# A change to a kernel

A Trainium2 kernel in raw Bass. Each change is traced through the code before it is run; then its result is given, and at the end why.

## The inputs

From the reference program:

~~~python
D_MODEL = 1024
BATCH = 1
SEQ = 512
DEPTH = 2
N_META = 16
BLOCK = 128
A_HEADS = 8
A_HEAD_DIM = 64
IDX_HEADS = 8
IDX_DIM = 64
TOPK_MAX = 256
N_BUCKETS = 32
MAX_DISTANCE = 128
B_HEADS = 4
B_QK_DIM = 128
B_V_DIM = 256
ROPE_BASE = 10000.0
C_HEADS = 16
C_HEAD_DIM = 64
D_FF = 2816
CONV_WIDTH = 3
EPS = 1e-6
A_Q = A_HEADS * A_HEAD_DIM
A_IQ = IDX_HEADS * IDX_DIM
B_QK = B_HEADS * B_QK_DIM
B_V = B_HEADS * B_V_DIM
EVEN_SPLITS = [A_Q, A_Q, A_Q, A_IQ, IDX_DIM, IDX_HEADS, B_QK, B_QK, B_V, B_V]
EVEN_IN = sum(EVEN_SPLITS)
EVEN_OUT = A_Q + B_V
C_W = C_HEADS * C_HEAD_DIM
ODD_IN = 3 * C_W
DEPTH_2 = 1
HEAD_DIM = 64
FOX_HEADS = 4
FOX_W = FOX_HEADS * HEAD_DIM
CONV_W = 256
CONV_K = 3
MLSTM_HEADS = 4
MLSTM_W = MLSTM_HEADS * HEAD_DIM
MLSTM_CHUNK = 64
SWA_Q_HEADS = 8
SWA_KV_HEADS = 2
SWA_W = SWA_Q_HEADS * HEAD_DIM
SWA_KV_W = SWA_KV_HEADS * HEAD_DIM
WINDOW = 128
Q_BLOCK = 128
REL_BUCKETS = 32
REL_MAX_DIST = 128
N_BRANCH = 4
IN_COLS = sum(SPLIT_SIZES)
def setup_inputs(seed=0):
    out = dict(first_inputs(seed))
    for name, value in second_inputs(seed + 1).items():
        if name != "x":
            out[name + "_2"] = value
    return out
def setup_inputs(seed=0):
    import zlib
    import numpy as np
    out = dict(_drawn_inputs(seed))
    spreads = {}
    factors = {'ffn_conv_b': 5.952,
     'fox_q_gain_2': 6.751,
     'fox_k_gain_2': 8.0,
     'mlstm_i_bias_2': 200.0,
     'mlstm_h_gain_2': 3.963,
     'swa_q_gain_2': 8.0,
     'swa_k_gain_2': 8.0,
     'swa_sinks_2': 171.665,
     'rel_bias_2': 2.968}
    for name, (base, spread) in spreads.items():
        noise = np.random.default_rng([zlib.crc32(name.encode()), seed]).standard_normal(out[name].shape)
        drawn = base * np.exp(spread * noise) if base else spread * noise
        out[name] = __import__('jax').numpy.asarray(drawn.astype(out[name].dtype))
    for name, factor in factors.items():
        out[name] = (out[name] * factor).astype(out[name].dtype)
    return out
~~~

## The kernel

This version passes the check below. Parts that the changes do not touch are left out, as marked.

~~~python
from contextlib import ExitStack, contextmanager
import numpy as np
import concourse.bass as bass
from concourse import mybir
F32 = mybir.dt.float32
F32R = mybir.dt.float32r
ALU = mybir.AluOpType
ACT = mybir.ActivationFunctionType
AX_X = mybir.AxisListType.X
P = 128
D = 1024
KB = D // P
META = 16
# ... lines 14 to 18 left out
T2 = SEQ
# ... lines 20 to 45 left out
        self.sem, self.made, self.read = sem, Count(), {}
    def by(self, ins, k=1):
        ins.then_inc(self.sem, k)
        self.made.step(k)
    def reader(self, who):
        return self.read.setdefault(who, Count())
    def take(self, eng, who, k=1):
        eng.wait_ge(self.sem, self.reader(who).step(k))
    def last(self, eng):
        eng.wait_ge(self.sem, self.made.value())
# ... lines 56 to 61 left out
def make_plan():
    plan, at = {}, 0
# ... lines 64 to 73 left out
    for l in range(3):
# ... lines 75 to 84 left out
        for c, (_, n) in enumerate(CHUNKS):
# ... lines 86 to 94 left out
    at = 0
# ... lines 96 to 103 left out
CONSTS = {"ident": (0, 128), "ones": (128, 128), "causal": (256, 512), "causalT": (768, 128)}
NCONST = 896
EXTRA = {}
def lay_extra():
# ... lines 108 to 114 stand in the diff
NEXTRA = lay_extra()
KEYTILE = [(s, min(P, T1 - P * s)) for s in range(5)]
PIECES = [(4, 512, 528), (3, 384, 528), (2, 256, 528), (1, 128, 528), (0, 264, 528), (0, 0, 264)]
TILE_AT = [0, 528, 928, 1200, 1344]
TRI = 1360
def program(nc, xT, w_all, params, consts, extra, sinks, relb1, relb2, scratch, out):
    ctx = ExitStack()
    with ctx:
        def sb(name, shape, dt=F32):
            return ctx.enter_context(nc.sbuf_tensor(name, shape, dt))
        def sem(name):
            return ctx.enter_context(nc.semaphore(name))
        def signal(name):
            return Signal(sem(name))
        ps = ctx.enter_context(nc.psum_tensor("ps", [P, 8, 512], F32))
# ... lines 130 to 145 left out
        with nc.sbuf_tensor("Yf", [P, 2 * YW], F32) as Yf:
# ... lines 147 to 153 left out
        ARENA = 17040
        with nc.sbuf_tensor("arena_r", [P, ARENA], F32R) as arena_r:
            pass
        arena = sb("arena", [P, ARENA])
        def param(name, c=0, rows=P):
            a = PARAMS[name][0] + c
            return par[0:rows, a:a + 1]
# ... lines 161 to 163 left out
        ident, ones, causal, causalT = (const(n) for n in ("ident", "ones", "causal", "causalT"))
        class Cut:
            def __init__(self, at=0, arena=arena):
                self.at, self.arena = at, arena
                self.end = 2 * YW if arena is Yf else ARENA
            def __call__(self, words, rows=P, **dims):
                v = self.arena[0:rows, self.at:self.at + words]
                self.at += words
# ... lines 172 to 187 left out
        y_ready = signal("y_ready")
        sq_made, sq_used, rms_sum, rms_std = (signal(n) for n in ("sq_made", "sq_used", "rms_sum", "rms_std"))
        n_hi = signal("n_hi")
# ... lines 191 to 196 stand in the diff
            "hn_sq", "hn_sum", "hn_std", "hn_done", "v_made", "v_copied", "tb_copied", "tb_lo", "idx_dup",
            "idx_dup_read", "p_scores", "p_lo", "p_logits", "p_exp", "p_scaled", "p_turned", "p_copied", "p_av",
            "p_hi", "row_log", "row_scan", "bc_made", "bc_copied", "m_w", "m_wd", "m_s", "m_a", "m_o", "m_ss",
            "m_std", "mg_sum", "mg_hi", "memset_done", "stage_dve", "o_used", "row_done", "gain_both", "rs_first",
# ... lines 201 to 207 stand in the diff
        block = ctx.enter_context(nc.Block())
        @contextmanager
        def loop(eng, trips, counts):
# ... lines 211 to 231 left out
        def pe_first(pe, units, T, before=None, both=False):
            js, ns = unit(*units[3])
            xh, xl = normed(T)
            for group in [(k, units[:3]) for k in range(KB)] + [(k, units[3:]) for k in range(KB)]:
# ... lines 236 to 238 left out
                for stage, b in group[1]:
# ... lines 240 to 246 left out
                    for part, (w, x) in enumerate(((wh, xh), (wh, xl), (wl, xh))):
                        for h, (c0, c1) in enumerate(spans(T, b)):
                            mm = pe.matmul(ps[:, 2 * j + h, 0:c1 - c0], w[:, j, k, :], moving(x, k, c0, c1),
                                           start=(k == 0 and part == 0), stop=(k == KB - 1 and part == 2))
# ... lines 251 to 261 left out
        def three_products(pe, bank, j, k, x, blk, first, last, T=T1):
            for part, (w, x_) in enumerate(((wh, x[0]), (wh, x[1]), (wl, x[0]))):
                for h, (c0, c1) in enumerate(halves(T)):
                    mm = pe.matmul(ps[:, bank + h, 0:c1 - c0], w[:, j, k, :], moving(x_, blk, c0, c1),
                                   start=(first and part == 0), stop=(last and part == 2))
            return mm
        def woven_group(pe, u, k, bank, before, x=None, last=KB - 1, T=T1):
# ... lines 269 to 275 left out
        def woven_evac(v, u, bank, dst, scale=1.0):
            v.wait_ge(unit_done[u % 4], u // 4 + 1)
            o, src, r = cols(dst, T1), ps[:, bank:bank + 2, 0:264], cols(rs_view(T1), T1)
# ... lines 279 to 287 left out
        def pe_units(pe, stage, T, src=None, blocks=tuple(range(KB)), groups=None, only=None, start=0, ready=None):
            sh, sl = src if src else normed(T)
            def body(i):
                for b in (range(stage.units) if only is None else only):
# ... lines 292 to 295 left out
                    gs = groups(b) if groups else [(0, (sh, sl), list(enumerate(blocks)))]
                    for bank, (sh_, sl_), ks in gs:
                        for at, (k, blk) in enumerate(ks):
                            if ready is not None and b == 0:
                                pe.wait_ge(y_ready.sem, ready + k + 1)
                            for part, (w, x) in enumerate(((wh, sh_), (wh, sl_), (wl, sh_))):
                                for h, (c0, c1) in enumerate(spans(T, b)):
                                    mm = pe.matmul(ps[:, 2 * j + h + bank, 0:c1 - c0], w[:, j, k, :],
                                                   moving(x, blk, c0, c1), start=(at == 0 and part == 0),
                                                   stop=(at == len(ks) - 1 and part == 2))
# ... lines 306 to 311 left out
        def rs_view(T):
            return Yf[:, KB * T1:KB * T1 + T] if T != T2 else arena[:, ARENA - T2:ARENA]
        def evac_units(v, stage, T, dst, scale=1.0, only=None):
            r = cols(rs_view(T), T)
            for b in (range(stage.units) if only is None else only):
                j, n = unit(stage, b)
                v.wait_ge(unit_done[j], n)
                o = cols(dst[:, b, :], T)
# ... lines 320 to 325 left out
        def evac_trip(v, stage, i, dst, n):
            for b in range(n):
                j, k = unit(stage, b, i)
                v.wait_ge(unit_done[j], k)
                v.tensor_tensor(dst[:, b], acc(j, T2), rs_view(T2), ALU.mult).then_inc(acc_free[j], 1)
        def split_hi(act, j, landed):
            act.wait_ge(raw_landed[j // 2], landed)
            act.activation(wh[:, j], raw[:, j // 2, :, P * (j % 2):P * (j % 2) + P], ACT.Copy).then_inc(hi_split, 1)
# ... lines 334 to 341 left out
        def evac_act(act, stage, T, dst, func, only=None):
            for b in (range(stage.units) if only is None else only):
# ... lines 344 to 346 left out
                sig["gate_act"].by(act.activation(dst[:, b, :], dst[:, b, :], func))
# ... lines 348 to 357 left out
        YBLK = {T: (lambda part, T=T: part[:, 0:(KB if T == T1 else 10) * T].rearrange("p (b t) -> p b t", t=T))
# ... lines 359 to 365 left out
        def rsqrt(act, done, dst, src, bias, scale):
            acts.by(act.activation(dst, src, ACT.Ln, bias=bias, scale=scale))
            acts.last(act)
            done.by(act.activation(dst, dst, ACT.Exp, scale=-0.5))
        def norm_pe(pe, T, j, both):
            views = norm_views(T, both)
            sq_used.take(pe, "pe", KB)
            for h, (c0, c1) in enumerate(halves(T)):
                mm = pe.matmul(ps[:, 2 * j + h, 0:c1 - c0], ones, views[1][:, c0:c1], start=True, stop=True)
            if both:
                mm = pe.matmul(ps[:, 2 * j + 1, :], ones, views[3], start=True, stop=True)
            rms_sum.by(mm)
        def norm_act(act, stage, T, off, gain, first, then=None, both=False):
# ... lines 379 to 381 left out
            for b in range(KB):
# ... lines 383 to 394 left out
                n_hi.by(act.activation(normed(T)[0][:, b], norm_cols(x, T), ACT.Copy, scale=param(gain, b)))
# ... lines 396 to 419 left out
        def norm_dve(v, stage, T, off, gain, first, both=False):
            views = norm_views(T, both)
            xh, xl = normed(T)
            for b in range(KB + 1):
                if b < KB and stage is not None:
                    residual_unit(v, stage, T, off, b // 4, b % 4)
                if b:
                    c = b - 1
                    n_hi.take(v, "dve")
                    h_ready.by(v.scalar_tensor_tensor(out=xl[:, c], in0=norm_cols(X[:, c, off:off + T], T),
                                                      scalar=param(gain, c), in1=xh[:, c].bitcast(F32),
                                                      op0=ALU.mult, op1=ALU.subtract))
# ... lines 432 to 458 left out
        def ffn_act(act, l):
# ... lines 460 to 462 left out
            for c, (m0, n) in enumerate(CHUNKS):
# ... lines 464 to 467 left out
                with loop(act, n // 2, counts) as i:
# ... lines 469 to 476 left out
                    for mm in range(2):
                        j, k = unit(st, 2 + mm, i)
                        act.wait_ge(acc_free[j], k)
                        sig["prod_hi"].by(act.activation(
                            YBLK[TU](Yh)[:, bass.ds(i * 2 + mm, 1), :].rearrange("p a n -> p (a n)"), t[:, mm],
                            ACT.Copy))
# ... lines 483 to 487 left out
        def ffn_dve(v, l, off):
# ... lines 489 to 493 left out
            for c, (m0, n) in enumerate(CHUNKS):
# ... lines 495 to 502 left out
                with loop(v, n // 2, counts) as i:
# ... lines 504 to 531 left out
                    for mm in range(2):
# ... lines 533 to 536 left out
                        y_ready.by(v.tensor_tensor(YBLK[TU](Yl)[:, yb, :].rearrange("p a n -> p (a n)"), t[:, mm],
                                                   YBLK[TU](Yh)[:, yb, :].rearrange("p a n -> p (a n)").bitcast(F32),
                                                   ALU.subtract))
# ... lines 540 to 542 left out
        def ffn_pe(pe, l):
            T, TU = FFN_T[l]
            pe_first(pe, [(PLAN[f"ffn{l}_up0"], b) for b in range(4)], T)
            for c, (m0, n) in enumerate(CHUNKS):
# ... lines 547 to 550 left out
        def turn_pe(pe, jobs, between=None, base=6, first=0):
            for n, (parts, _) in enumerate(jobs, first):
# ... lines 553 to 555 left out
                for src, col, *at in parts:
# ... lines 557 to 561 left out
        def flip_over(pe, dst, src, at=0):
            p, f = src.shape
            if f == P and p == P:
                return pe.transpose(dst, src, ident)
            return pe.matmul(dst, src, ident[at:at + p, at:at + p], start=True, stop=True)
# ... lines 567 to 571 left out
        def centred_copy(act, d, job, q, base):
            for rows, _, dst in job[1]:
                for hh in range(2):
                    src, x = ps[0:rows, base + q, 256 * hh:256 * hh + 256], dst[:, 256 * hh:256 * hh + 256]
# ... lines 576 to 651 left out
        def pairs_views(cut, tail, width=T1):
            L, PT = cut(4 * width, a=2, h=2), cut(2 * 640, h=2)
            D, small = tail(4 * P, a=2, h=2), tail(20)
# ... lines 655 to 797 left out
        def dsa_cases(d):
            cases = []
            for i, (q0, q1) in enumerate(QTILE):
                R, K = q1 - q0, P * i + META
                for b in range(4):
# ... lines 803 to 827 left out
                    rows = P if i else META
# ... lines 829 to 903 left out
        def dsa_act(act):
# ... lines 905 to 907 left out
            act.dma_start(d["cap"], extra[:, a:a + P]).then_inc(tables_landed.sem, 16)
# ... lines 909 to 931 left out
        def dsa_dve(v):
# ... lines 933 to 958 left out
            dst = [(d["vT"], 1.0), (d["q"], 64 ** -0.5), (d["k"], 1.0)]
            for tick in range(TICKS):
                if tick == 4:
                    tables_split(v, d["tables"]["hank"], *d["TBhl"])
                    v.wait_ge(tables_landed.sem, 16)
# ... lines 964 to 1123 left out
        def ret_first_pe(pe):
# ... lines 1125 to 1127 left out
            for n in range(4):
                for k in range(KB if n < 3 else 0):
                    woven_group(pe, u + n + 1, k, G0_BANK[n + 1], u + n - 1)
                if n == 0:
                    pe.wait_ge(tables_landed.sem, RET_TABLES[0])
# ... lines 1133 to 1136 left out
        def ret_pe(pe, g, fill):
# ... lines 1138 to 1156 left out
            if g:
                pe.wait_ge(tables_landed.sem, RET_TABLES[1])
# ... lines 1159 to 1205 left out
        def ret_first_act(act):
            d = ret_views()
            for name, dst, n in (("cos", d["cos"], T1), ("sin", d["sin"], T1), ("rot", d["rot"], P),
                                 ("decay", d["decay"].rearrange("p b t -> p (b t)"), 2 * T1)):
                a = EXTRA[name][0]
                act.dma_start(dst, extra[:, a:a + n]).then_inc(tables_landed.sem, 16)
            evac_act(act, PLAN["b_g0"], T1, d["G"], ACT.Silu)
        def ret_act(act, g, fill):
            d = ret_views()
            act.preload_act_table_set("natural_log_exp_and_others")
            if g:
                act.wait_ge(sig["ret_a"].sem, 12)
                a = EXTRA["decay"][0] + 2 * T1
                act.dma_start(d["decay"].rearrange("p b t -> p (b t)"), extra[:, a:a + 2 * T1])\
                   .then_inc(tables_landed.sem, 16)
# ... lines 1221 to 1267 left out
        def ret_lo(v, d, g, hh):
            for b in range(2):
                i = ret_block(g, 2 * hh + b)
                v.wait_ge(sig["ret_hi"].sem, 4 * g + 2 * hh + b + 1)
                sig["ret_lo"].by(v.tensor_tensor(YBLK[T1](Yl)[:, i], d["t"][:, b], YBLK[T1](Yh)[:, i].bitcast(F32),
                                                 ALU.subtract))
        def ret_first_dve(v):
            d = ret_views()
            for n in range(4):
                woven_evac(v, PLAN["b_g0"].first + n, G0_BANK[n], d["G"][:, n, :])
                if n == 0:
                    v.wait_ge(tables_landed.sem, RET_TABLES[0])
                rot_dve(v, d, 0, n, ROT_BANK[n])
        def ret_dve(v, g, fill):
# ... lines 1282 to 1289 left out
            if g:
                v.wait_ge(tables_landed.sem, RET_TABLES[1])
# ... lines 1292 to 1350 left out
        def stick_views():
# ... lines 1352 to 1360 left out
            return dict(V=V, start=start, vT=vT, keep=keep, rest=rest, AT=AT, AX=AX)
        def by_head(ap, x, at=0):
            w = STEP_WIDTH[x]
            return ap[:, at:at + 2 * w].rearrange("p (h n) -> p h n", h=2)
        def o_sums(rows, c0, c1):
            return ps[rows, A_BANK, 508 + c0:508 + c1] if c1 <= LEAD else ps[rows, A_BANK + 1, c0 - LEAD:c1 - LEAD]
# ... lines 1367 to 1403 left out
        def stick_turn(pe, d, m):
# ... lines 1405 to 1412 left out
            for slot, at in enumerate(STEP_SLOTS[x]):
# ... lines 1414 to 1416 left out
        def stick_av(pe, d, m):
# ... lines 1418 to 1421 left out
            for t, tiles in STEP_AV[x]:
                c0, c1 = (0, LEAD) if t < 0 else (LEAD + P * t, LEAD + P * t + P)
                for i, (s, slot) in enumerate(tiles):
# ... lines 1425 to 1477 left out
        def stick_act(act):
            d = stick_views()
            split_after(act, PLAN["c_v"], range(8))
            a, w = EXTRA["stickstart"]
            act.dma_start(d["start"], extra[:, a:a + w]).then_inc(tables_landed.sem, 16)
# ... lines 1483 to 1486 left out
            for n in range(STEPS + 2):
# ... lines 1488 to 1500 left out
                if x == 1 and n >= 4:
                    act.wait_ge(sig["o_used"].sem, n - 1)
                    sig["oT_hi"].by(act.activation(rest_cols(Yh, b - 1), o_sums(slice(0, P), LEAD, T3), ACT.Copy))
                if x == 2 and n < STEPS:
                    act.wait_ge(sig["o_used"].sem, n - 1)
                    sig["lead_hi"].by(act.activation(lead_cols(Yh, b), o_sums(slice(0, P), 0, LEAD), ACT.Copy))
                if 0 <= n - 1 < STEPS:
# ... lines 1508 to 1512 left out
                    if e:
                        act.activation(d["AX"][:, 0:e], ps[:, A_BANK, 0:e], ACT.Copy)
                    sig["a_copied"].by(act.activation(d["AT"], ps[:, bank:bank + 2, :], ACT.Copy))
# ... lines 1516 to 1522 left out
        def stick_dve(v):
# ... lines 1524 to 1530 left out
            for x, w in enumerate(STEP_WIDTH):
# ... lines 1532 to 1534 left out
            v.wait_ge(tables_landed.sem, 16 + 80 + 16)
            for n in range(STEPS + 2):
# ... lines 1537 to 1546 left out
                if x == 1 and n >= 4:
                    v.wait_ge(sig["oT_hi"].sem, b)
                    sig["oT_lo"].by(v.tensor_tensor(rest_cols(Yl, b - 1), o_sums(slice(0, P), LEAD, T3),
                                                    rest_cols(Yh, b - 1).bitcast(F32), ALU.subtract))
                if x == 2 and n < STEPS:
                    v.wait_ge(sig["lead_hi"].sem, b + 1)
                    sig["lead_lo"].by(v.tensor_tensor(lead_cols(Yl, b), o_sums(slice(0, P), 0, LEAD),
                                                      lead_cols(Yh, b).bitcast(F32), ALU.subtract))
# ... lines 1555 to 1557 left out
        WOVEN = PLAN["woven"].first
# ... lines 1559 to 1567 left out
        def fill_dve(v, u, k):
            if k == KB - 1:
                dst, scale = fill_outs()[u - WOVEN]
                v.wait_ge(unit_done[u % 4], u // 4 + 1)
                src = ps[:, fill_bank(u), :]
                if scale == 1.0:
                    ins = v.tensor_tensor(dst, src, rs_view(T2), ALU.mult)
                else:
                    ins = v.scalar_tensor_tensor(out=dst, in0=src, scalar=scale, in1=rs_view(T2), op0=ALU.mult,
                                                 op1=ALU.mult)
                ins.then_inc(acc_free[u % 4], 1)
        def fill_outs():
            d = b2_views()
            outs = [(d["mo"][:, b], 1.0) for b in range(2)] + [(d["sv"], 1.0)]
            outs += [(d["m_vT"][:, b], 1.0) for b in range(2)] + [(d["m_q"][:, b], 64 ** -0.5) for b in range(2)]
# ... lines 1583 to 1596 stand in the diff
            wide = lambda word0, n: at(word0, n * T2, a=n)
            blocks = lambda *places: [at(word0, T2) for word0 in places]
            return dict(
                consts, rows=at(0, T2, rows=68), M=at(512, T2, rows=4), u=at(1024, T2, rows=4),
                f_V=at(3072, 1024, t=4), NC=at(4096, 2048, h=4), f_L=at(6144, 2048, a=2, h=2),
                f_PT=at(8192, 1024, h=2), f_D=at(9216, 512, a=2, h=2), z=at(9728, T2, rows=68),
                l=at(10240, T2, rows=64), one=at(10752, T2, rows=64), f_sq=wide(6144, 2), f_rs=wide(7168, 2),
# ... lines 1604 to 1613 left out
                hi=Cut(2560, arena_r)(8 * T2, b=8), lo=Cut(6656, arena_r)(8 * T2, b=8))
# ... lines 1615 to 1618 left out
        def hn_sum(pe, n, sq, ring, bank):
# ... lines 1620 to 1622 left out
            sig["hn_sum"].by(pe.matmul(ps[:, bank + n % 2, :], b2_views()["blockones"], sq[:, n % ring], start=True,
# ... lines 1624 to 1630 left out
                  e / 64)
        def hn_apply(v, n, x, gain, rs, ring):
            v.wait_ge(sig["hn_std"].sem, hn_base[ring] + n + 1)
            sig["hn_done"].by(v.scalar_tensor_tensor(out=x, in0=x, scalar=gain, in1=rs[:, n % ring], op0=ALU.mult,
# ... lines 1635 to 1641 stand in the diff
        def fox_cases(d):
            cases = []
            for t in range(4):
                for b in range(2):
# ... lines 1646 to 1656 left out
                    cases.append(dict(
                        R=P, K=K, scores=scores, src=[ps[:, hh, 0:K] for hh in range(2)],
                        add=[d["NC"][:, 2 * b + hh, 0:K] for hh in range(2)], tiles=tiles,
                        copies=[(d["f_PT"][:, :, 0:K], ps[:, T_BANK:T_BANK + 2, 0:K])],
                        yh=YBLK[T2](Yh)[:, b, q0:q0 + P], yl=YBLK[T2](Yl)[:, b, q0:q0 + P], sink=None))
# ... lines 1662 to 1670 stand in the diff
        def fox_pe(pe, fill):
            d = b2_views()
            pe_first(pe, [(PLAN[n], b) for n in ("f_v", "f_q") for b in range(2)], T2, both=True)
            for n in ("f_k", "f_small"):
# ... lines 1675 to 1677 left out
            pe.wait_ge(tables_landed.sem, TB1 + 16 * len(CONSTS2) + 16)
            turn_pe(pe, v_jobs(d["f_vT"], d["f_V"], T2, 2), lambda n: fill(1))
            for n in range(4):
                hn_sum(pe, n, d["f_sq"], 2, 0)
                fill(2)
            sig["row_scan"].take(pe, "pe")
            sig["u_made"].by(pe.matmul(ps[0:4, 2, :], d["selu"], d["rows"], start=True, stop=True))
# ... lines 1685 to 1691 stand in the diff
            turned_all(pe, "pe")
            pairs_pe(pe, fox_cases(d), fox_pairs(d), DSA_STEPS, fox_fill(fill))
        def fox_act(act, fill):
            d = b2_views()
            for n in ("f_v", "f_q", "f_k"):
                split_after(act, PLAN[n], range(2))
# ... lines 1698 to 1704 stand in the diff
            act.activation(d["ident_r"], ident, ACT.Copy)
            act.activation(d["causal_r"], causal[:, 384:512], ACT.Copy)
            j, n = unit(PLAN["f_small"], 0)
            act.wait_ge(acc_free[j], n)
            split_hi(act, j, (n + 1) * 16)
            bias = par[64:68, PARAMS["rowbias"][0]:PARAMS["rowbias"][0] + 1]
            sig["row_bias"].by(act.activation(d["rows"][64:68], d["z"][64:68], ACT.Identity, bias=bias))
# ... lines 1712 to 1717 left out
            sig["row_log"].by(act.activation(d["l"], d["l"], ACT.Ln, bias=1.0))
            fill(8)
            turn_copy(act, "act", v_jobs(d["f_vT"], d["f_V"], T2, 2))
            items = fox_items(d)
# ... lines 1722 to 1739 stand in the diff
                if n == 6 and part:
                    sig["mo_den"].take(act, "act")
                    acts.by(act.activation(d["mo"], d["mo"], ACT.Ln))
# ... lines 1743 to 1745 left out
        def fox_dve(v, fill):
# ... lines 1747 to 1757 left out
            dve.by(v.scalar_tensor_tensor(out=d["l"], in0=d["z"][0:64], scalar=0.0, in1=d["l"], op0=ALU.min,
                                          op1=ALU.subtract))
            dve.last(v)
            sig["row_bias"].take(v, "dve")
            sig["row_scan"].by(v.tensor_tensor_scan(d["rows"][0:64], d["one"], d["l"], 0.0, ALU.mult, ALU.add))
# ... lines 1763 to 1775 stand in the diff
                if n == 4:
                    sig["mo_exp"].take(v, "dve")
                    sig["mo_den"].by(v.tensor_scalar(d["mo"], d["mo"], CAP, 1.0, ALU.min, ALU.add))
            pairs_dve(v, fox_cases(d), fox_pairs(d), DSA_STEPS, fox_fill(fill), between)
        MP = [(b, s) for b in range(2) for s in range(4)]
        def mlstm_turns(d):
            rows = [(d["u"][:, P * t:P * t + P], 4 * t) for t in range(4)]
            return [(rows, [(P, (0, 16), d["ue"])])] + v_jobs(d["m_vT"], d["m_V"], T2, 2)
# ... lines 1784 to 1792 left out
        def mlstm_av(pe, d, n):
# ... lines 1794 to 1797 left out
            for bank in (O_AT, O_AT + 1):
                for hh in range(2):
                    w = d["m_V"][:, s, P * b + 64 * hh:P * b + 64 * hh + 64] if bank == O_AT else ones[:, 0:64]
                    mm = pe.matmul(ps[64 * hh:64 * hh + 64, bank, P * s:T2], w, d["AT"][:, n % 2, hh, 0:T2 - P * s],
                                   start=(s == 0), stop=(s == 3), skip_group_check=True)
            sig["m_o"].by(mm)
        def mlstm_sum(pe, d, b):
            pe.wait_ge(sig["m_sq"].sem, b + 1)
            sig["m_ss"].by(pe.matmul(ps[:, O_AT + 1, :], d["blockones"], d["sq"], start=True, stop=True))
# ... lines 1807 to 1820 stand in the diff
            for n in range(9):
                if n < 8:
                    mlstm_z(pe, d, n)
                    fill(4)
# ... lines 1825 to 1834 left out
        def mlstm_w(act, d, n):
# ... lines 1836 to 1839 left out
            for hh in range(2):
                h = 2 * b + hh
                ins = act.activation(d["W"][:, n % 2, hh, 0:T2 - P * s], d["NC"][:, h, P * s:T2], ACT.Exp,
                                     bias=d["ue"][:, 4 * s + h:4 * s + h + 1])
# ... lines 1844 to 1854 left out
        def mlstm_hi(act, d, b):
            act.wait_ge(sig["m_y"].sem, b + 1)
            sig["m_hi"].by(act.activation(YBLK[T2](Yh)[:, 4 + b], d["h"], ACT.Copy))
        def swa_items(d):
            return d["s_q"] + [d["s_k"]]
        def mlstm_act(act, fill):
            d = b2_views()
            sig["bc_made"].take(act, "act")
            sig["bc_copied"].by(act.activation(d["NC"], ps[:, 0:4, :], ACT.Copy))
# ... lines 1864 to 1870 left out
            sig["sink_neg"].last(act)
# ... lines 1872 to 1920 left out
        def mlstm_lo(v, d, b):
            v.wait_ge(sig["m_hi"].sem, b + 1)
            sig["m_lo"].by(v.tensor_tensor(YBLK[T2](Yl)[:, 4 + b], d["h"], YBLK[T2](Yh)[:, 4 + b].bitcast(F32),
                                           ALU.subtract))
        def mlstm_dve(v, fill):
            d = b2_views()
            v.wait_ge(tables_landed.sem, TB1 + 16 * len(CONSTS2) + 16)
            sig["sink_neg"].by(v.tensor_scalar(d["sink"], d["sink"], -1.0, None, ALU.mult))
            sig["sink_neg"].last(v)
# ... lines 1930 to 1949 left out
        def swa_cases(d):
            cases = []
            for b in range(4):
                for t in range(4):
# ... lines 1954 to 1963 left out
                    cases.append(dict(
                        R=P, K=K, scores=scores, src=[ps[:, hh, 0:K] for hh in range(2)],
                        add=[d["TB"][:, b + 4 * hh, 0:K][:, ::-1] for hh in range(2)], tiles=tiles,
                        copies=[(d["s_PT"][:, :, 0:K], ps[:, T_BANK:T_BANK + 2, 0:K])], sink=[d["sink"][:, b + 4 * hh:b + 4 * hh + 1] for hh in range(2)],
                        yh=YBLK[T2](Yh)[:, 6 + b, q0:q0 + P], yl=YBLK[T2](Yl)[:, 6 + b, q0:q0 + P]))
            return cases
        def swa_pairs(d):
            return dict(L=d["s_L"], PT=d["s_PT"], D=d["s_D"], **pairs_small(d["small"]))
# ... lines 1972 to 1974 left out
        def swa_fill(fill, last=None):
            def work(n, part):
                if n < SWA_STEPS:
                    fill((3, 0)[part])
                elif last is not None and part and n < SWA_STEPS + 2:
# ... lines 1980 to 1993 left out
        def swa_act(act, fill):
# ... lines 1995 to 2004 left out
            def between(n, part):
                more(n, part)
                if n in (6, 11) and part:
                    b = n // 6 - (n == 6)
                    sig["cv_tmp"].take(act, "act")
                    sig["cv_hi"].by(act.activation(YBLK[T2](Yh)[:, 2 + b], d["cc"][:, b], ACT.Copy))
# ... lines 2011 to 2027 left out
        def conv_lo(v, d, b):
            sig["cv_hi"].take(v, "dve")
            lo = YBLK[T2](Yl)[:, 2 + b]
            sig["cv_lo"].by(v.tensor_tensor(lo, d["cc"][:, b], YBLK[T2](Yh)[:, 2 + b].bitcast(F32), ALU.subtract))
# ... lines 2032 to 2051 left out
        def merge_first(pe, i):
# ... lines 2053 to 2060 left out
            for at, (k, blk) in enumerate(ks):
# ... lines 2062 to 2086 left out
        def merge_act(act):
            d = b2_views()
            for i in range(4):
# ... lines 2090 to 2098 left out
                for mm in range(2):
                    sig["mg_sum"].take(act, "act")
                    sig["mg_hi"].by(act.activation(d["hi"][:, 2 * i + mm], d["MG"][:, mm], ACT.Copy))
        def merge_dve(v):
            d = b2_views()
            t, MG = d["t"], d["MG"]
            for i in range(4):
# ... lines 2106 to 2113 left out
                for mm in range(2):
                    for a, (b, bank) in enumerate(((mm, 0), (mm, 1), (2 + mm, 0), (2 + mm, 1))):
# ... lines 2116 to 2132 left out
                for mm in range(2):
                    sig["mg_hi"].take(v, "dve")
                    y_ready.by(v.tensor_tensor(d["lo"][:, 2 * i + mm], MG[:, mm], d["hi"][:, 2 * i + mm].bitcast(F32),
                                               ALU.subtract))
                y_ready.last(v)
        @block.sync
        def _(sp):
# ... lines 2140 to 2149 left out
            sp.dma_start(cst[:, :], consts).then_inc(cst_landed, 16)
# ... lines 2151 to 2166 left out
        def _(pool):
            pool.memset(eps[:, 0:1], EPS).then_inc(pool_zero, 1)
            pool.memset(eps[:, 1:2], 64 * EPS).then_inc(pool_zero, 1)
            def split_lo(i):
                for j in range(4):
                    pool.wait_ge(hi_split, i * 4 + (j + 1))
                    pool.tensor_tensor(wl[:, j], raw[:, j // 2, :, P * (j % 2):P * (j % 2) + P],
                                       wh[:, j].bitcast(F32), ALU.subtract).then_inc(split_ready[j], 1)
# ... lines 2175 to 2247 left out
def bucket(n):
# ... lines 2249 to 2251 left out
    return np.where(n < 16, n, np.minimum(large, 31))
def const_arrays():
    c = np.zeros((P, NCONST), np.float32)
    e = np.zeros((P, NEXTRA), np.float32)
    p, f = np.arange(P)[:, None], np.arange(P)[None, :]
    def put(a, table, name, v):
        at = table[name][0]
        a[:v.shape[0], at:at + v.shape[1]] = v
    put(c, CONSTS, "ident", (p == f).astype(np.float32))
    put(c, CONSTS, "ones", np.ones((P, P), np.float32))
    put(c, CONSTS, "causal", np.concatenate([np.zeros((P, 384)), np.where(f > p, NEG, 0.0)], 1))
    put(c, CONSTS, "causalT", np.where(p > f, NEG, 0.0))
    put(e, EXTRA, "cap", np.where(f <= p, CAP, -CAP))
    put(e, EXTRA, "blockones", (p // 64 == f // 64).astype(np.float32))
    begin = np.where(np.arange(T1)[None, :] == P - p, 1.0, 0.0)
    lead = np.where(np.arange(META)[None, :] == np.maximum(LEAD - p, 0), 1.0, 0.0)
    put(e, EXTRA, "stickstart", np.concatenate([begin, lead], 1))
    put(e, EXTRA, "rot", np.where(p == f + 64, -1.0, 0.0) + np.where(p + 64 == f, 1.0, 0.0))
    half = 64
    inv = (1.0 / (np.float32(10000.0) ** (np.arange(half, dtype=np.float32) / half))).astype(np.float32)
    ang = (np.arange(T1, dtype=np.float32)[:, None] * inv[None, :]).astype(np.float64).T
    put(e, EXTRA, "cos", np.concatenate([np.cos(ang)] * 2, 0))
    put(e, EXTRA, "sin", np.concatenate([np.sin(ang)] * 2, 0))
    diff = np.arange(T1)[None, :] - p
# ... lines 2276 to 2286 stand in the diff
    b = np.arange(32)[:, None]
    hot = (bucket(dist)[None, :] == b) & (np.arange(384) < 383)[None, :]
    back = np.append(np.arange(382, -1, -1), 383)
    put(e, EXTRA, "onehot1", (hot.astype(np.float32) - (b == 31))[:, back])
    valid = ((dist >= 0) & (dist < 128))[None, :]
    put(e, EXTRA, "onehot2", np.concatenate([hot & valid, ~valid], 0).astype(np.float32)[:, back])
    return c, e
def lay_weights(a):
    wide = np.zeros((UNITS, P, KB, P), np.float32)
    at = [0]
    def put(cols_):
        k = -(-cols_.shape[0] // P)
        wide[at[0], :, 0:k, 0:cols_.shape[1]] = cols_.reshape(k, P, cols_.shape[1]).transpose(1, 0, 2)
        at[0] += 1
    def many(w, c0, n):
        for m in range(n):
            put(w[:, c0 + P * m:c0 + P * m + P])
# ... lines 2304 to 2312 left out
    put(w[:, 2048:2120])
# ... lines 2314 to 2327 left out
    small = np.zeros((D, 68), np.float32)
    small[:, 0:4], small[:, 32:36], small[:, 64:68] = w[:, 768:772], w[:, 2312:2316], w[:, 2308:2312]
    put(small)
    many(w, 2316, 2), many(w, 3212, 1), many(w, 2052, 2), many(w, 1540, 2), many(w, 1796, 2)
    order = np.concatenate([np.arange(64) + 64 * h for b in range(4) for h in (b, b + 4)])
    many(w[:, 2572:3084][:, order], 0, 4), many(w, 3084, 1)
    many(w, 772, 2), many(w, 1284, 2), many(w, 1028, 2)
    first = np.concatenate([a["w_fox_out_2"][0], a["w_conv_out_2"][0]], 0)
    second = np.concatenate([a["w_mlstm_out_2"][0], a["w_swa_out_2"][0][order]], 0)
# ... lines 2337 to 2345 left out
def lay_small(a):
    par = np.zeros((P, NPARAM), np.float32)
    def put(name, v):
        at = PARAMS[name][0]
        par[:v.shape[0], at:at + v.shape[1]] = v
    blocks = lambda v: v.reshape(-1, P).T
    put("g_mix0", blocks(a["norm_mix"][0])), put("g_mix1", blocks(a["norm_mix"][1]))
    put("g_ffn0", blocks(a["norm_ffn"][0])), put("g_ffn1", blocks(a["norm_ffn"][1]))
    put("g_final", blocks(a["norm_final"])), put("g_attn", blocks(a["attn_norm_2"][0]))
    put("g_ffn2", blocks(a["ffn_norm_2"][0])), put("gn", blocks(a["even_gn_gain"][0]))
    for l in range(2):
        w = np.concatenate([a["ffn_conv_w"][l], a["ffn_conv_b"][l][None]], 0)
        put(f"conv{l}", w.reshape(4, FB, P).transpose(2, 1, 0).reshape(P, 4 * FB))
    put("conv2", a["conv_w_2"][0].reshape(3, 2, P).transpose(2, 1, 0).reshape(P, 6))
    for name, src in (("fq", "fox_q_gain_2"), ("fk", "fox_k_gain_2"), ("sq", "swa_q_gain_2"), ("sk", "swa_k_gain_2")):
        put(name, np.concatenate([a[src][0]] * 2)[:, None])
    put("mh", blocks(a["mlstm_h_gain_2"][0]))
    rows = np.zeros((68, 1), np.float32)
    rows[0:4, 0], rows[32:36, 0], rows[64:68, 0] = a["fox_f_bias_2"][0], a["mlstm_f_bias_2"][0], a["mlstm_i_bias_2"][0]
    put("rowbias", rows)
    return par
def kernel(**inputs):
# ... lines 2368 to 2370 left out
    consts, extra = const_arrays()
    arrays = {
        "xT": np.ascontiguousarray(np.concatenate([a["meta_tokens"], a["x"][0]], 0).T),
        "w_all": lay_weights(a), "params": lay_small(a), "consts": consts, "extra": extra,
# ... lines 2375 to 2382 left out
    program(nc, h["xT"], h["w_all"], h["params"], h["consts"], h["extra"], h["sinks"], h["relb1"], h["relb2"], scratch,
# ... lines 2384 to 2386 left out
~~~

## The check

Each version is built for the chip and then run in the instruction-level simulator with its race detector on. The run must end, and the outputs must be finite and agree with the reference within bounds. A version can fail by a data race, a semaphore race, a deadlock, NaN or inf, wrong values, a read of memory that it has not written, or a refusal by the build. The simulator fills memory that was never written with NaN and refuses most reads of bytes that still belong to an earlier tile.

## Change 1, to the kernel above

~~~diff
--- before.py
+++ after.py
@@ -108,7 +108,7 @@
     at = 0
     for name, cols in (("cap", 128), ("blockones", 128), ("stickstart", 544), ("rot", 128),
                        ("cos", 528), ("sin", 528), ("decay", 4 * 528), ("selneg", 512), ("onehot1", 384),
-                       ("onehot2", 384), ("sele1", 256), ("sele2", 256), ("selu", 4)):
+                       ("onehot2", 384), ("sele", 256), ("selu", 4)):
         EXTRA[name] = (at, cols)
         at += cols
     return at
@@ -191,6 +191,7 @@
         tables_landed = signal("tables_landed")
         out_stored = sem("out_stored")
         b_landed, v_written = sem("b_landed"), sem("v_written")
+        parts_packed = sem("parts_packed")
         sig = {n: signal(n) for n in (
             "g_conv", "g_silu", "prod_hi", "cv_tmp", "cv_hi", "cv_lo", "idx", "idx_relu", "idx_added", "z_made",
             "e_made", "oT_hi", "oT_lo", "rot_made", "rot_done", "ret_s", "ret_a", "ret_o", "ret_var", "ret_std",
@@ -201,7 +202,7 @@
             "rs_mean", "rs_second", "gate_act", "row_bias", "out_gate", "u_made", "u_read", "mo_exp", "m_sq",
             "e_read", "m_h", "m_hi", "m_y", "m_lo", "ret_t", "ret_sum", "ret_sq", "ret_hi", "ret_y", "ret_lo",
             "mo_den", "mo_done", "m_den", "m_rd", "a_made", "lead_lo", "a_turned", "a_copied", "s_made", "lead_hi",
-            "sink_neg")}
+            "sink_neg", "sel_made", "part_hi", "part_rest", "part_mid", "part_lo")}
         turn_done = [signal(f"turn_done{q}") for q in range(2)]
         turn_out = [signal(f"turn_out{q}") for q in range(2)]
         turn_count = {}
@@ -1583,14 +1584,41 @@
             outs += [(d["m_k"][:, b], 1.0) for b in range(2)] + [(q, 1.0) for q in d["s_q"]] + [(d["s_k"], 1.0)]
             outs += [(d[n][:, b], 1.0) for n in ("cu", "cc", "cb") for b in range(2)]
             return outs + [(g, 1.0) for g in d["G"]]
+        PART_AT = 32
+        def part_hi(act, d, x, rows):
+            sig["part_hi"].by(act.activation(d["part_hi_r"][0:rows], x, ACT.Copy))
+        def part_rest(v, d, x, rows):
+            sig["part_hi"].take(v, "dve")
+            sig["part_rest"].by(v.tensor_tensor(d["part_rest"][0:rows], x, d["part_hi_r"][0:rows].bitcast(F32),
+                                                ALU.subtract))
+        def part_mid(act, d, rows):
+            sig["part_rest"].take(act, "act")
+            sig["part_mid"].by(act.activation(d["part_mid_r"][0:rows], d["part_rest"][0:rows], ACT.Copy))
+        def part_lo(v, d, rows):
+            sig["part_mid"].take(v, "dve")
+            sig["part_lo"].by(v.tensor_tensor(d["part_lo_r"][0:rows], d["part_rest"][0:rows],
+                                              d["part_mid_r"][0:rows].bitcast(F32), ALU.subtract))
+        def part_pack(act, d, dst, at, row):
+            for n, name in enumerate(("part_hi", "part_mid", "part_lo")):
+                act.dma_start(dst[at + 4 * n:at + 4 * n + 4], d[name][row:row + 4]).then_inc(parts_packed, 16)
         def b2_views():
             def at(word0, words, rows=P, where=arena, **dims):
                 return Cut(word0, where)(words, rows=rows, **dims)
+            def parts(word0, words, n, where=arena):
+                return where[PART_AT:PART_AT + n, word0:word0 + words]
             def y(part, blk, n, **dims):
                 return at(part * YW + blk * T2, n * T2, where=Yf, **dims)
             c = Cut(1536)
-            consts = dict(blockones=c(P), selneg=c(4 * P, rows=4, h=4), sele1=c(256, rows=68), sele2=c(256, rows=4),
-                          selu=c(4, rows=68), small=c(20), sink=c(8), ue=c(16))
+            consts = dict(blockones=c(P), selu=c(4, rows=68), small=c(20), sink=c(8), ue=c(16))
+            neg, e = c.at, c.at + 4 * P
+            c.at += 4 * P + 256
+            consts.update(selneg=parts(neg, 4 * P, 12), selneg_r=parts(neg, 4 * P, 12, arena_r), sele=parts(e, 256, 24),
+                          sele_r=parts(e, 256, 24, arena_r))
+            for name, word0, n in (("f_parts", 512, 12), ("m_parts", 1024, 24)):
+                consts[name], consts[name + "_r"] = parts(word0, T2, n), parts(word0, T2, n, arena_r)
+            for name, word0 in (("part_hi", 9216), ("part_mid", 15872), ("part_lo", 10240)):
+                consts[name], consts[name + "_r"] = at(word0, T2), at(word0, T2, where=arena_r)
+            consts["part_rest"] = at(9728, T2)
             r = Cut(c.at, arena_r)
             consts.update(ident_r=r(P), causal_r=r(P))
             assert r.at <= 3072
@@ -1635,7 +1663,7 @@
                                                      op1=ALU.mult))
         hn_base = {2: 0, 1: 4}
         TB1 = 16 + 80 + 16
-        CONSTS2 = ("blockones", "selneg", "sele1", "sele2", "selu")
+        CONSTS2 = ("blockones", "selneg", "sele", "selu")
         DSA_STEPS, FOX_STEPS, SWA_STEPS = 20, 8, 16
         def fox_items(d):
             return [d["f_q"][:, 0], d["f_q"][:, 1], d["f_k"][:, 0], d["f_k"][:, 1]]
@@ -1662,9 +1690,9 @@
             return cases
         def fox_pairs(d):
             return dict(L=d["f_L"], PT=d["f_PT"], D=d["f_D"], **pairs_small(d["small"]))
-        def spread_pe(pe, selneg, row):
+        def spread_pe(pe, d, parts):
             for h in range(4):
-                mm = pe.matmul(ps[:, h, :], selneg[:, h, :], row, start=True, stop=True)
+                mm = pe.matmul(ps[:, h, :], d["selneg_r"][:, P * h:P * h + P], parts, start=True, stop=True)
             sig["bc_made"].by(mm)
         def fox_fill(fill):
             return lambda n, part: fill((5, 0)[part] if n < FOX_STEPS else (0, 3 - (n == FOX_STEPS + 2))[part])
@@ -1685,7 +1713,9 @@
             fill(4)
             pe.wait_ge(sig["hn_std"].sem, 4)
             sig["u_read"].take(pe, "pe")
-            spread_pe(pe, d["selneg"], d["rows"][0:4])
+            pe.wait_ge(parts_packed, 6 * 16)
+            sig["sel_made"].take(pe, "pe")
+            spread_pe(pe, d, d["f_parts_r"])
             fill(8)
             sig["bc_copied"].take(pe, "pe")
             pe.wait_ge(sig["hn_done"].sem, 4)
@@ -1698,7 +1728,6 @@
             for name in CONSTS2:
                 a, n = EXTRA[name]
                 dst = d[name]
-                dst = dst.rearrange("p h c -> p (h c)") if name == "selneg" else dst
                 act.dma_start(dst, extra[0:dst.shape[0], a:a + n]).then_inc(tables_landed.sem, 16)
             act.dma_start(d["sink"], bass.AP(tensor=sinks.tensor, offset=0, ap=[[0, P], [1, 8]]))\
                .then_inc(tables_landed.sem, 16)
@@ -1722,18 +1751,39 @@
             for n in range(5):
                 if n < 4:
                     hn_square(act, n, items[n], d["f_sq"], 2)
+                if n == 1:
+                    sig["row_scan"].take(act, "act")
+                    part_hi(act, d, d["rows"], 68)
+                if n == 2:
+                    part_mid(act, d, 68)
                 if n:
                     hn_root(act, n - 1, d["f_rs"], 2, 0, n <= 2)
+                if n == 3:
+                    sig["part_lo"].take(act, "act")
+                    part_pack(act, d, d["f_parts"], 0, 0)
+                    part_pack(act, d, d["m_parts"], 12, 32)
+                    act.wait_ge(tables_landed.sem, TB1 + 16 * len(CONSTS2) + 16)
+                    for name in ("selneg", "sele"):
+                        ins = act.activation(d[name + "_r"], d[name], ACT.Copy)
+                    sig["sel_made"].by(ins)
+                if n:
                     fill(2)
             fill(4)
             sig["u_made"].take(act, "act")
             sig["u_read"].by(act.activation(d["u"], ps[0:4, 2, :], ACT.Copy))
             sig["bc_made"].take(act, "act")
             sig["bc_copied"].by(act.activation(d["NC"], ps[:, 0:4, :], ACT.Copy))
+            sig["row_done"].take(act, "act")
+            act.wait_ge(parts_packed, 6 * 16)
+            part_hi(act, d, d["M"], 4)
             fill(12)
+            part_mid(act, d, 4)
             more = fox_fill(fill)
             def between(n, part):
                 more(n, part)
+                if n == 1 and part:
+                    sig["part_lo"].take(act, "act")
+                    part_pack(act, d, d["m_parts"], 0, 0)
                 if n == 2 and part:
                     act.wait_ge(acc_free[(WOVEN + 1) % 4], (WOVEN + 1) // 4 + 1)
                     sig["mo_exp"].by(act.activation(d["mo"], d["mo"], ACT.Exp, scale=-1.0))
@@ -1763,13 +1813,22 @@
             items = fox_items(d)
             for n in range(4):
                 hn_apply(v, n, items[n], param("fq" if n < 2 else "fk"), d["f_rs"], 2)
+                if n == 0:
+                    sig["row_scan"].last(v)
+                    part_rest(v, d, d["rows"], 68)
+                if n == 1:
+                    part_lo(v, d, 68)
                 fill(2)
             fill(4)
             v.wait_ge(sig["u_read"].sem, 1)
             sig["row_done"].by(v.tensor_tensor_scan(d["M"], d["one"][0:4], d["u"], 0.0, ALU.mult, ALU.max))
             fill(12)
+            sig["row_done"].last(v)
+            part_rest(v, d, d["M"], 4)
             sig["bc_copied"].take(v, "dve")
             def between(n):
+                if n == 0:
+                    part_lo(v, d, 4)
                 x = X[:, n, META:META + T2]
                 sig["stage_dve"].by(v.scalar_tensor_tensor(out=x, in0=x, scalar=param("g_final", n), in1=first_rs(),
                                                            op0=ALU.mult, op1=ALU.mult))
@@ -1807,14 +1866,13 @@
         def mlstm_pe(pe, fill):
             d = b2_views()
             pe.wait_ge(sig["p_lo"].sem, DSA_STEPS + FOX_STEPS)
-            sig["row_done"].take(pe, "pe")
-            spread_pe(pe, d["selneg"], d["M"])
+            pe.wait_ge(parts_packed, 9 * 16)
+            spread_pe(pe, d, d["m_parts_r"][0:12])
             turn_pe(pe, mlstm_turns(d), lambda n: fill(1))
             fill(3)
             sig["bc_copied"].take(pe, "pe")
             for b in range(2):
-                pe.matmul(ps[:, 2 + b, :], d["sele1"][:, P * b:P * b + P], d["rows"], start=True, stop=False)
-                mm = pe.matmul(ps[:, 2 + b, :], d["sele2"][:, P * b:P * b + P], d["M"], start=False, stop=True)
+                mm = pe.matmul(ps[:, 2 + b, :], d["sele_r"][:, P * b:P * b + P], d["m_parts_r"], start=True, stop=True)
             sig["e_made"].by(mm)
             fill(8)
             turned_all(pe, "pe")
@@ -2276,11 +2334,11 @@
     decay = [np.where(diff >= 0, np.exp(np.maximum(diff, 0) * np.log(1.0 - 2.0 ** (-5.0 - h))), 0.0) * P ** -0.5
              for h in range(4)]
     put(e, EXTRA, "decay", np.concatenate(decay, 1))
-    put(e, EXTRA, "selneg", np.concatenate([np.where(np.arange(4)[:, None] == h, -1.0, 0.0) * np.ones((4, P))
+    part = np.arange(24)[:, None]
+    put(e, EXTRA, "selneg", np.concatenate([np.where(part[0:12] % 4 == h, -1.0, 0.0) * np.ones((12, P))
                                             for h in range(4)], 1))
     row, pair = np.arange(68)[:, None], np.concatenate([np.arange(P) // 64, np.arange(P) // 64 + 2])[None, :]
-    put(e, EXTRA, "sele1", np.where(row == 32 + pair, -1.0, 0.0))
-    put(e, EXTRA, "sele2", np.where(row[0:4] == pair, -1.0, 0.0))
+    put(e, EXTRA, "sele", np.where(part % 4 == pair, -1.0, 0.0))
     put(e, EXTRA, "selu", np.where(row == 64 + np.arange(4)[None, :], 1.0, np.where(row == 32 + np.arange(4)[None, :],
                                                                                     -1.0, 0.0)))
     dist = 255 - np.arange(384)
~~~

### Trace

1. The diff, in order.
- `EXTRA`: `sele1`, `sele2` (256 each) become one `sele` (256).
- New bare semaphore `parts_packed`; new signals `sel_made`, `part_hi`, `part_rest`, `part_mid`, `part_lo`.
- New helpers. `b2_views` puts `selneg`, `sele`, `f_parts`, `m_parts` at partitions 32 and up, and `part_hi` at word 9216, `part_mid` 15872, `part_lo` 10240, `part_rest` 9728.
- `CONSTS2`: five names become four.
- `spread_pe` uses f32r operands with K=12 into banks 0 to 3.
- `fox_pe` waits for `parts_packed` 96 and `sel_made`.
- `fox_act`: plain `selneg` DMA, splits, packs, in-place conversion.
- `fox_dve`: `part_rest`, `part_lo`, twice each.
- `mlstm_pe`: waits for 144; one K=24 matmul per `b` instead of two.
- Host tables `selneg` (12 rows) and `sele` (24 rows).

2. Arithmetic and tables. `part % 4 == h` with -1 picks rows h, h+4, h+8, the hi, mid and lo parts of row h, so the sum is -(hi+mid+lo). For `m_parts`, rows 0..11 hold parts of M (`part_pack(..., d["m_parts"], 0, 0)`) and rows 12..23 parts of rows 32..35 (`12, 32`). Formerly `sele1` took row 32+pair and `sele2` M[pair], both -1. `part % 4 == pair`, pair 0..3, gives the same total. Three parts keep the precision of a float32 row. Values close.

3. Layout of the constants. `Cut(1536)`: blockones to 1664, selu 1668, small 1688, sink 1696, ue 1712. Then `neg` = 1712..2224, `e` = 2224..2480, `ident_r` to 2608, `causal_r` to 2736; `r.at <= 3072` holds. `f_parts` is at words 512..1024, partitions 32..43, beside `M`, which has the same words on partitions 0..3: disjoint. `m_parts`, words 1024..1536, partitions 32..55, against `u` on 0..3: disjoint.

4. Operands. Both matmul operands start at partition 32 with 12 or 24 rows, inside one 32-row strip. The Trainium skill's TensorE page, on small-K packing, allows row tiles starting at 0/32/64/96. Outputs are 512 float32, one bank each. `d["m_parts_r"][0:12]` is partitions 32..43 and matches `selneg_r`. Are the parts rounded for f32r? The activations write through `part_hi_r` and `part_mid_r`, DVE through `part_lo_r`; the DMA then moves those bytes through float32 views. How the builder regards that copy is not shown. `selneg` and `sele` are rewritten in place through `_r` views; 0 and -1 survive.

5. Table loads. The four names give 4*16, plus sink 16; `TB1 + 16 * len(CONSTS2) + 16` follows automatically. `dst.shape[0]` is 12 and 24 for the new views, matching the host rows. Act waits for the total before the conversion, and PE takes `sel_made`, attached to the second conversion on the same in-order queue. Closed for the fox spread and for mlstm's later `sele_r`.

6. First split, `rows`. Act at n=1: `sig["row_scan"].take`, then reads all 68 rows. Rows 64..67 come from act's `row_bias`, which DVE took before making `row_scan`, so they are complete. DVE: `sig["row_scan"].last(v)`, then `part_rest`. `part_rest` overlies `z` (9728): the printed readers of z are the row-bias activation and the DVE `l` instruction, both finished before `row_scan`. `part_lo` overlies `l` (10240), whose last printed reader is the scan, waited by `.last(v)`. `part_hi` overlies `f_D` (9216..9728), not yet used by the fox pairs. Closed on the printed lines; `part_mid` at 15872 has neighbours in left-out lines.

7. First split, possible cycle? Act n=1 makes part_hi before root 0; DVE n=0 applies 0 after root 0, then makes `part_rest`. Act n=2 makes `part_mid`, then root 1. DVE n=1 applies 1, then `part_lo`. Act n=3 takes `part_lo`. Each wait points to an earlier item on the other queue: no cycle there. The visible fills between them stay balanced, PE's `fill(2)` per item against act's and DVE's.

8. First pack. Six DMAs post 96. PE waits 96 before reading `f_parts_r`; act waits 96 before the second `part_hi`. Only the full total is waited for, so sharing the semaphore is sound. The DMA sources written by act are complete, since `part_lo.take` follows DVE's takes of `part_hi` and `part_mid`.

9. Second split, M. Act takes `row_done`, waits 96, then writes `part_hi_r[0:4]`, words 9216..9727 of partitions 0..3. `fill(12)` follows. DVE, after its `fill(12)`, waits `row_done` and writes `part_rest`; act makes `part_mid` and enters `pairs_act` (through the left-out call). DVE's `between(0)` makes `part_lo`. Only at `n == 1 and part` does act issue `part_pack(act, d, d["m_parts"], 0, 0)`, which reads `part_hi[0:4]`, `part_mid[0:4]`, `part_lo[0:4]`. Three more DMAs give 144, the count mlstm's PE waits for.

10. Does anything else write the sources between the split and the end of these DMAs? `f_D=at(9216, 512, a=2, h=2)` is words 9216..9727 on all 128 partitions. `part_hi` is `("part_hi", 9216)` with T2=512 words: exactly the same bytes. `fox_pairs` returns `D=d["f_D"]` and the fox pairs run with it for `FOX_STEPS` = 8, cases with `R=P`, so partitions 0..3 are included. Its shape, two buffers of two heads of 128 words, is that of a per-step matrix reused every second step: step 0 at 9216..9471, step 1 at 9472..9727, step 2 at 9216 again. No line that writes D is printed; likely D is written for each step before that step is turned.

11. What orders those writes against the pack? The pack is issued in tick 1, after act has passed tick 0. If so, D of step 0 can be written in tick 0 or early tick 1, ahead of the DMA: then part_hi of M is already lost in columns 0..255. D of steps 1 and 2 would then fall in ticks 1 to 3, around the transfer. For a write in these fox pairs to be safe after the read, its engine would have to wait for `parts_packed`, or for a later signal of an engine that has waited for it. The printed waits on that semaphore are PE's 96, act's 96 and PE's 144 in `mlstm_pe`, the last only after all fox steps. DVE's `between` in fox holds no such wait. An act instruction after the DMA issue does not show that the transfer finished: the Trainium skill's DMA page says data completion is known only by the full semaphore count. So the DMA read of `part_hi[0:4]` and such a D write would be unordered.

12. The other two sources. `part_rest` and `part_lo` for M lie at 9728 and 10240, where z and l are dead; `f_D` ends at 9728. No printed fox buffer overlaps them. Semaphore counts of `part_*` are two each with one reader per stage; no surplus.

13. mlstm. PE waits 144 and the earlier `p_lo` total, then spreads. `e_made` now comes from the second single matmul, start and stop both True, into banks 2 and 3 after `bc_copied.take`. Closed.

14. Forecast. The met fault is `part_hi` for M sharing bytes with `f_D` while the pack DMA is deferred into tick 1 of the fox pairs. The race detector should report a D write against the pending DMA read. If the D writes happened to be ordered ahead, wrong values of M's high part would follow instead. That no D write is printed keeps some doubt.

Verdict before the run: it fails with a data race (chance of passing: 17 in 100).

### Result

The version read memory that it had not written, or went out of bounds.

~~~text
RuntimeError: Attempt to read data for sbuf tensor arena (id: 19) accessed memory that's potentially conflicting with
  - arena_r (line 155, 
~~~

## Trying a fix

The message refuses a read through `arena` (id: 19) of bytes conflicting with `arena_r` (line 155); the rest is cut. `part_hi` and `part_mid` on act and `part_lo` on DVE write `arena_r` views, but the change's `part_pack` reads the same words through `arena`. The mirror slip follows: it writes `f_parts` and `m_parts` through `arena`, while PE reads their `_r` views. A repair reads the sources from `arena_r` bitcast to F32, and converts the packed rows on act, as `selneg` already is; a float32r DMA destination would be a cast, which act cannot issue. Separately, steps 10 and 11's overlap of `part_hi` with `f_D` likely races, so M's pack must land before act enters the fox pairs.

~~~diff
--- before.py
+++ after.py
@@ -1601,5 +1601,6 @@
         def part_pack(act, d, dst, at, row):
             for n, name in enumerate(("part_hi", "part_mid", "part_lo")):
-                act.dma_start(dst[at + 4 * n:at + 4 * n + 4], d[name][row:row + 4]).then_inc(parts_packed, 16)
+                src = d[name + "_r"][row:row + 4].bitcast(F32)
+                act.dma_start(dst[at + 4 * n:at + 4 * n + 4], src).then_inc(parts_packed, 16)
         def b2_views():
             def at(word0, words, rows=P, where=arena, **dims):
@@ -1764,5 +1765,6 @@
                     part_pack(act, d, d["m_parts"], 12, 32)
                     act.wait_ge(tables_landed.sem, TB1 + 16 * len(CONSTS2) + 16)
-                    for name in ("selneg", "sele"):
+                    act.wait_ge(parts_packed, 6 * 16)
+                    for name in ("selneg", "sele", "f_parts"):
                         ins = act.activation(d[name + "_r"], d[name], ACT.Copy)
                     sig["sel_made"].by(ins)
@@ -1779,10 +1781,11 @@
             fill(12)
             part_mid(act, d, 4)
+            sig["part_lo"].take(act, "act")
+            part_pack(act, d, d["m_parts"], 0, 0)
+            act.wait_ge(parts_packed, 9 * 16)
+            sig["sel_made"].by(act.activation(d["m_parts_r"], d["m_parts"], ACT.Copy))
             more = fox_fill(fill)
             def between(n, part):
                 more(n, part)
-                if n == 1 and part:
-                    sig["part_lo"].take(act, "act")
-                    part_pack(act, d, d["m_parts"], 0, 0)
                 if n == 2 and part:
                     act.wait_ge(acc_free[(WOVEN + 1) % 4], (WOVEN + 1) // 4 + 1)
@@ -1826,8 +1829,7 @@
             sig["row_done"].last(v)
             part_rest(v, d, d["M"], 4)
+            part_lo(v, d, 4)
             sig["bc_copied"].take(v, "dve")
             def between(n):
-                if n == 0:
-                    part_lo(v, d, 4)
                 x = X[:, n, META:META + T2]
                 sig["stage_dve"].by(v.scalar_tensor_tensor(out=x, in0=x, scalar=param("g_final", n), in1=first_rs(),
@@ -1867,5 +1869,5 @@
             d = b2_views()
             pe.wait_ge(sig["p_lo"].sem, DSA_STEPS + FOX_STEPS)
-            pe.wait_ge(parts_packed, 9 * 16)
+            sig["sel_made"].take(pe, "pe")
             spread_pe(pe, d, d["m_parts_r"][0:12])
             turn_pe(pe, mlstm_turns(d), lambda n: fill(1))
~~~

Each read now uses the tensor that last wrote its bytes. Act converts `f_parts` after 96 and all 24 `m_parts` rows after 144; PE takes `sel_made` once for each spread. M's parts are packed before act's first fox exponent, on which D likely depends. Act and DVE alternate without a visible cycle. The first refusal may have hidden an overlap of `part_mid` at word 15872 with left-out views or fills, or a race elsewhere, so doubt remains. Chance of passing: 62 in 100.

The patched version passed the check.

The run confirms the ownership cause: the patched version passed, though not on a chip. On these bytes the patch only quiets the check: the activations on `f_parts` and `m_parts` rewrite rounded values. Moving M's pack adds order that no run showed to be needed, and gives up its deferral into the fox pairs. "must land before act enters the fox pairs" is unproven, a guess that left-out lines write D; `part_hi` still shares words with `f_D`.

## Why change 1 failed

The rule comes from the check's text: most reads must go through the tensor to which the bytes belong, even where two tensors share addresses. `arena_r` is released at once and `arena`, of the same size, is allocated next. Before the change, `spread_pe` read `rows` and `M` as float32 views of `arena`, so no second name was involved.

On a chip a copy between the same addresses carries the same bytes, so only the checker objects.

The trace in hindsight. Step 4 went wrong. It noted that "the DMA then moves those bytes through float32 views" and left the effect as "not shown", judging only rounding and never ownership. Step 8 passed the same sources because their writes were complete, without asking under which name they were written. Step 13 closed PE's reads of `m_parts_r`, though the pack had written those bytes through `arena`; the same rule applies to them and to `f_parts_r` in step 8. Step 12 counted `part_rest` among the pack's sources, but `part_pack` reads `part_mid` in its place, whose words that step left unchecked. `merge_dve` shows the working form: bytes written through `arena_r` as `d["hi"]` are read as `d["hi"][:, 2 * i + mm].bitcast(F32)`.

Steps 10, 11 and 14 found a real overlap of words 9216 to 9727 between `part_hi` and `f_D`, but forecast a race without a printed D write. The run of the failing version reported a refused read instead. The patched version packs M's parts earlier, so its pass does not show whether the deferred pack would race.

To carry over. Where two SBUF tensors are laid over the same bytes, list for each new read the name that last wrote those bytes, DMA sources and destinations included. A read of rounded data as float32 should bitcast the view that wrote it, not use the other tensor's view.
